# A change to a kernel

A Trainium2 kernel in Tile for eight cores. Each change is traced through the code before it is run; then its result is given, and at the end why.

## The inputs

From the reference program:

~~~python
D_MODEL = 1024
BATCH = 1
SEQ = 1024
DEPTH = 2
RET_HEADS = 4
RET_DK = 128
RET_DV = 256
RET_CHUNK = 128
RET_QK_W = RET_HEADS * RET_DK
RET_V_W = RET_HEADS * RET_DV
DN_HEADS = 8
DN_DK = 128
DN_DV = 128
DN_CHUNK = 64
DN_QK_W = DN_HEADS * DN_DK
DN_V_W = DN_HEADS * DN_DV
CONV_K = 4
CONV_W = 2 * DN_QK_W + DN_V_W
ROPE_BASE = 10000.0
EPS = 1e-6
SPLITS = (RET_QK_W, RET_QK_W, RET_V_W, RET_V_W,
          DN_QK_W, DN_QK_W, DN_V_W, DN_V_W, DN_HEADS, DN_HEADS,
          D_MODEL, D_MODEL)
IN_W = sum(SPLITS)
kernel_name = "hybrid_retention_gated_deltanet_parallel"
_drawn_inputs = setup_float32
def setup_float32(seed: int = 0) -> dict:
    key = jax.random.key(0)
    ks = jax.random.split(key, 12)
    f32 = jnp.float32
    x = jax.random.normal(ks[0], (BATCH, SEQ, D_MODEL), f32)
    norm_gain = 1.0 + 0.02 * jax.random.normal(ks[1], (DEPTH, D_MODEL), f32)
    w_in = jax.random.normal(ks[2], (DEPTH, D_MODEL, IN_W), f32) * D_MODEL ** -0.5
    conv_w = jax.random.normal(ks[3], (DEPTH, CONV_K, CONV_W), f32) * CONV_K ** -0.5
    a_log = jnp.log(jax.random.uniform(ks[4], (DEPTH, DN_HEADS), f32, 1.0, 16.0))
    dt = jnp.exp(jax.random.uniform(ks[5], (DEPTH, DN_HEADS), f32, np.log(1e-3), np.log(1e-1)))
    dt_bias = dt + jnp.log(-jnp.expm1(-dt))
    dn_norm_gain = 1.0 + 0.02 * jax.random.normal(ks[6], (DEPTH, DN_DV), f32)
    w_up_ret = jax.random.normal(ks[7], (DEPTH, RET_V_W, D_MODEL), f32) * RET_V_W ** -0.5
    w_up_dn = jax.random.normal(ks[8], (DEPTH, DN_V_W, D_MODEL), f32) * DN_V_W ** -0.5
    w_out = jax.random.normal(ks[9], (DEPTH, D_MODEL, D_MODEL), f32) * D_MODEL ** -0.5
    final_gain = 1.0 + 0.02 * jax.random.normal(ks[10], (D_MODEL,), f32)
    return {"x": x, "norm_gain": norm_gain, "w_in": w_in, "conv_w": conv_w, "a_log": a_log,
            "dt_bias": dt_bias, "dn_norm_gain": dn_norm_gain, "w_up_ret": w_up_ret,
            "w_up_dn": w_up_dn, "w_out": w_out, "final_gain": final_gain}
def setup_float32(seed=0):
    import zlib
    import numpy as np
    out = dict(_drawn_inputs(seed))
    spreads = {}
    factors = {'dn_norm_gain': 6.295, 'final_gain': 2.92}
    for name, (base, spread) in spreads.items():
        noise = np.random.default_rng([zlib.crc32(name.encode()), seed]).standard_normal(out[name].shape)
        drawn = base * np.exp(spread * noise) if base else spread * noise
        out[name] = __import__('jax').numpy.asarray(drawn.astype(out[name].dtype))
    for name, factor in factors.items():
        out[name] = (out[name] * factor).astype(out[name].dtype)
    return out
def setup_inputs():
    return {k: jnp.asarray(v).astype(jnp.bfloat16) for k, v in setup_float32(0).items()}
~~~

## The kernel

This version passes the check below. Parts that the changes do not touch are left out, as marked.

~~~python
import numpy as np
import ml_dtypes
import concourse.bass as bass
from concourse import mybir
BF = mybir.dt.bfloat16
F32 = mybir.dt.float32
# ... lines 7 to 12 stand in the diff
EPS = 1e-6
GROUP = [list(range(8))]
def input_shard_spec():
    return {"x": (None, ("core_a", "core_b", "hbm"), None)}
def _tables():
    bf = ml_dtypes.bfloat16
    half = 64
    inv = np.power(10000.0, -np.arange(half, dtype=np.float64) / half)
    pos = np.arange(1024, dtype=np.float64)
# ... lines 22 to 24 left out
    rope = np.concatenate([cos, sin], 1).astype(bf)
    eye = np.eye(P)
    rot = np.zeros((P, P))
    for m in range(64):
        rot[m + 64, m] = -1.0
        rot[m, m + 64] = 1.0
    idx = np.arange(P)
    triu = (idx[:, None] <= idx[None, :]).astype(np.float64)
    maskneg = np.where(idx[:, None] <= idx[None, :], 0.0, -30000.0)
# ... lines 34 to 40 stand in the diff
        h = c // 2
        lg = np.log1p(-np.power(2.0, -5.0 - h))
        mr = np.where(idx[:, None] <= idx[None, :], np.exp(-(idx[:, None] + 1.0) * lg), 0.0) * (P ** -0.5)
        kd = np.exp((P - 1 - idx) * lg) * (P ** -0.5)
        gd = np.full(P, np.exp(P * lg))
        qd = np.exp((idx + 1.0) * lg)
        ret.append(np.concatenate([mr, kd[:, None], gd[:, None], qd[:, None]], 1))
    return rope, consts, np.concatenate(ret, 0).astype(np.float32), triu.astype(np.float32)
def kernel(tc, ins, outs):
    nc = tc.nc
    V, S, G, T = nc.vector, nc.scalar, nc.gpsimd, nc.tensor
# ... lines 52 to 57 left out
    w_in = ins["w_in"]
    from contextlib import ExitStack
    with ExitStack() as es:
        cp = es.enter_context(tc.sbuf_pool(name="const", bufs=1))
        wp = es.enter_context(tc.sbuf_pool(name="wts", bufs=1))
        ap = es.enter_context(tc.sbuf_pool(name="act", bufs=1))
        sp = es.enter_context(tc.sbuf_pool(name="small", bufs=2))
        pp = es.enter_context(tc.psum_pool(name="ps", bufs=1))
        def big():
            return pp.tile([P, 512], F32, tag="big", bufs=3, name="big")
        def inv():
            return pp.tile([P, 4, P], F32, tag="inv", bufs=3, name="inv")
# ... lines 70 to 95 stand in the diff
            return t
        gains = []
        W = []
        def load_weights(l):
            w = {}
            w["gn"] = bc(ins["norm_gain"][l, :], D, "gn", "gn")
            w["ba"] = wp.tile([P, 8, 2], BF, tag="wba", name="wba")
            nc.sync.dma_start(out=w["ba"][:, :, 0:1], in_=colslice(l, 7168, 1, pid))
            nc.sync.dma_start(out=w["ba"][:, :, 1:2], in_=colslice(l, 7176, 1, pid))
# ... lines 105 to 107 left out
            sc = sp.tile([P, 2], BF, tag="sc", name="sc")
            nc.sync.dma_start(out=sc[:, 0:1], in_=ins["a_log"][l, bass.ds(pid, 1)].partition_broadcast(P))
            nc.sync.dma_start(out=sc[:, 1:2], in_=ins["dt_bias"][l, bass.ds(pid, 1)].partition_broadcast(P))
            w["sc"] = sc
            cw = sp.tile([P, 3, 4], BF, tag="cw", name="cw")
            for i, off in enumerate((1024, 0, 2048)):
                nc.sync.dma_start(out=cw[:, i, :], in_=ins["conv_w"][l, :, bass.ds(pid * P + off, P)].rearrange("t c -> c t"))
            w["cw"] = cw
            w["rt"] = wp.tile([P, 8, 384], BF, tag="wrt", name="wrt")
            nc.sync.dma_start(out=w["rt"][:, :, 0:P], in_=colslice(l, 0, P, (pid >> 1) * P))
            nc.sync.dma_start(out=w["rt"][:, :, P:2 * P], in_=colslice(l, 512, P, (pid >> 1) * P))
# ... lines 119 to 133 stand in the diff
        rt = cp.tile([P, P + 3], F32, name="rett")
        nc.sync.dma_start(out=rt[:], in_=ret_d[bass.ds(pid * P, P), :])
        triuf = cp.tile([P, P], F32, name="triuf")
        nc.sync.dma_start(out=triuf[:], in_=triu_d[:, :])
        onesf = cp.tile([P, P], F32, name="onesf")
        V.memset(onesf[:], 1.0)
        fgain = cp.tile([P, D], BF, name="fgain")
# ... lines 141 to 157 stand in the diff
                T.transpose(ps[:, i, :], src(i), ident)
            if eng is S:
                S.copy(dst, ps[:])
            else:
# ... lines 162 to 175 stand in the diff
            for i in range(3):
                for t in range(4):
                    V.tensor_scalar(out=dg[:, i, t, :], in0=ident, scalar1=cwf[:, i, t:t + 1], scalar2=None, op0=ALU.mult)
            nega = sp.tile([P, 1], F32, tag="nega", name="nega")
            S.activation(out=nega[:], in_=w["sc"][:, 0:1], func=ACT.Exp)
            V.tensor_scalar(out=nega[:], in0=nega[:], scalar1=-1.0, scalar2=None, op0=ALU.mult)
            dtb = sp.tile([P, 1], F32, tag="dtb", name="dtb")
            V.tensor_copy(dtb[:], w["sc"][:, 1:2])
# ... lines 184 to 190 stand in the diff
            ab = sp.tile([P, 2, 8], F32, tag="ab", name="ab")
            V.scalar_tensor_tensor(out=ab[:], in0=s2[:], scalar=-1.0, in1=s2[:], op0=ALU.mult, op1=ALU.max)
            S.activation(out=ab[:], in_=ab[:], func=ACT.Exp, scale=-1.0)
            S.activation(out=ab[:], in_=ab[:], func=ACT.Ln, bias=1.0)
            spl = sp.tile([P, 2, 8], F32, tag="spl", name="spl")
            V.scalar_tensor_tensor(out=spl[:], in0=s2[:], scalar=0.0, in1=ab[:], op0=ALU.max, op1=ALU.add)
            lnb = sp.tile([P, 8], BF, tag="lnb", name="lnb")
            V.tensor_scalar(out=lnb[:], in0=spl[:, 0, :], scalar1=-1.0, scalar2=None, op0=ALU.mult)
            beta = sp.tile([P, 8], F32, tag="beta", name="beta")
            S.activation(out=beta[:], in_=spl[:, 0, :], func=ACT.Exp, scale=-1.0)
            g = sp.tile([P, 8], F32, tag="g", name="g")
            V.tensor_scalar(out=g[:], in0=spl[:, 1, :], scalar1=nega[:, 0:1], scalar2=None, op0=ALU.mult)
# ... lines 203 to 210 stand in the diff
            gcs = sp.tile([P, 2, 8], F32, tag="gcs", name="gcs")
            V.tensor_copy(gcs[:], pgc[:])
            e1 = sp.tile([P, 8], F32, tag="e1", name="e1")
            S.activation(out=e1[:], in_=gcs[:, 0, :], func=ACT.Exp)
            V.tensor_tensor(out=e1[:], in0=e1[:], in1=beta[:], op=ALU.mult)
            e2 = sp.tile([P, 8], F32, tag="e2", name="e2")
            V.tensor_tensor(out=e2[:], in0=gcs[:, 1, :], in1=gcs[:, 0, :], op=ALU.subtract)
            S.activation(out=e2[:], in_=e2[:], func=ACT.Exp)
            e3 = sp.tile([P, 8], F32, tag="e3", name="e3")
            S.activation(out=e3[:], in_=gcs[:, 1, :], func=ACT.Exp)
            hb = sp.tile([P, 8], F32, tag="hb", name="hb")
            V.tensor_scalar(out=hb[:], in0=beta[:], scalar1=0.5, scalar2=None, op0=ALU.mult)
# ... lines 223 to 257 stand in the diff
            v2 = ap.tile([P, 8, P], BF, tag="v2", name="v2")
            qT = ap.tile([P, D], BF, tag="qT", name="qT")
            for i in range(3):
                for hf in range(2):
# ... lines 262 to 268 stand in the diff
                        V.tensor_copy(raw[:, i, 3 + 512:3 + 1024], ps[:])
                for hf in range(2):
                    ps = big()
                    if i == 1:
                        for t in range(4):
                            T.matmul(ps[:], lhsT=dg[:, i, t, :], rhs=raw[:, i, hf * 512 + t:hf * 512 + t + 512],
                                     start=(t == 0), stop=(t == 3))
                        dst = qT[:, hf * 512:(hf + 1) * 512]
                    else:
                        for j in range(4):
                            n = 4 * hf + j
                            for t in range(4):
                                T.matmul(ps[:, j * P:(j + 1) * P], lhsT=raw[:, i, n * P + t:n * P + t + P],
                                         rhs=dg[:, i, t, :], start=(t == 0), stop=(t == 3))
                        dst = (k2 if i == 0 else v2)[:, 4 * hf:4 * hf + 4, :].rearrange("p a b -> p (a b)")
                    th = ap.tile([P, 512], BF, tag="th", bufs=2, name="th")
                    S.activation(out=th[:], in_=ps[:], func=ACT.Tanh, scale=0.5)
# ... lines 286 to 299 stand in the diff
                    transpose8(lambda n: kh[:, n, :], kT[:], S)
            sqq = ap.tile([P, D], BF, tag="sqq", name="sqq")
            G.tensor_tensor(out=sqq[:], in0=qT[:], in1=qT[:], op=ALU.mult)
# ... lines 303 to 316 stand in the diff
            G.tensor_tensor(out=QI[:, :, 0, :], in0=qT[:].rearrange("p (n t) -> p n t", n=8), in1=EB[:], op=ALU.mult)
            for n in range(8):
                G.tensor_scalar(out=QI[:, n, 1, :], in0=ident, scalar1=e3[:, n:n + 1], scalar2=None, op0=ALU.mult)
            LT = ap.tile([P, 8, P], BF, tag="LT", name="LT")
            for q in range(2):
                ps = inv()
                for j in range(4):
                    n = 4 * q + j
                    T.matmul(ps[:, j, :], lhsT=kT[:, n, :], rhs=kT[:, n, :], start=True, stop=True)
                V.tensor_tensor(out=LT[:, 4 * q:4 * q + 4, :], in0=ps[:], in1=DL[:, 4 * q:4 * q + 4, :], op=ALU.mult)
            for q in range(2):
                ps = inv()
                for j in range(4):
# ... lines 330 to 367 stand in the diff
                    n = 2 * q + j
                    T.matmul(ps[:, 2 * j:2 * j + 2, :], lhsT=X[n // 4][:, n % 4, :], rhs=AK[:, n, :, :], start=True, stop=True)
                S.copy(MN[:, 2 * q:2 * q + 2, :, :].rearrange("p a b c -> p (a b) c"), ps[:])
                ps = inv()
                for j in range(2):
                    n = 2 * q + j
# ... lines 374 to 395 stand in the diff
                for hf in range(2):
                    sl = slice(hf * 512, (hf + 1) * 512)
# ... lines 398 to 404 stand in the diff
                    ta = ap.tile([P, 512], BF, tag="ta", bufs=2, name="ta")
                    G.tensor_tensor(out=ta[:], in0=rqk[:, i, sl], in1=rope_t[:, hf * 512:(hf + 1) * 512], op=ALU.mult)
# ... lines 407 to 419 stand in the diff
            ps = misc([P, 8, P], BF)
# ... lines 421 to 427 stand in the diff
                    n = 4 * q + j
                    T.matmul(ps[:, j * P:(j + 1) * P], lhsT=qkT[:, 1, n * P:(n + 1) * P], rhs=qkT[:, 0, n * P:(n + 1) * P],
# ... lines 430 to 442 stand in the diff
                    Rn = ap.tile([P, P], BF, tag="Rst", bufs=2, name="Rst")
                    if n == 0:
                        V.tensor_copy(Rn[:], pS[:])
                    else:
# ... lines 447 to 531 stand in the diff
~~~

## The check

Each version is built for the chip and then run in the instruction-level simulator with its race detector on. The run must end, and the outputs must be finite and agree with the reference within bounds. A version can fail by a data race, a semaphore race, a deadlock, NaN or inf, wrong values, a read of memory that it has not written, or a refusal by the build. The simulator fills memory that was never written with NaN and refuses most reads of bytes that still belong to an earlier tile. Tile gives a tile its slot at its first write; tiles of one tag take their slots in the order in which the code first writes them, while other ready work may be reordered; a deadlock over slots is found when the kernel is built.

## Change 1, to the kernel above

~~~diff
--- before.py
+++ after.py
@@ -7,6 +7,7 @@
 ACT = mybir.ActivationFunctionType
 ALU = mybir.AluOpType
 AX = mybir.AxisListType
+NWB = 9
 P = 128
 NCH = 8
 D = 1024
@@ -34,7 +35,8 @@
     lv = []
     for m in (1, 2, 4, 8, 16, 32, 64):
         bi, bj = idx[:, None] // m, idx[None, :] // m
-        lv.append(np.where((bi == bj + 1) & (bi % 2 == 1), -1.0, 0.0))
+        full = np.where((bi == bj + 1) & (bi % 2 == 1), -1.0, 0.0)
+        lv.append(full.reshape(P, 64 // m, 2, m)[:, :, 0, :].reshape(P, 64))
     consts = np.concatenate([eye, rot, triu, maskneg, np.ones((P, P))] + lv, 1).astype(bf)
     ret = []
     for c in range(8):
@@ -70,26 +72,22 @@
         def misc(shape=None, dt=F32):
             return pp.tile(shape or [P, 512], dt, tag="misc", bufs=2, name="misc")
         xres = cp.tile([P, D], F32, name="xres")
-        xb = ap.tile([P, D], BF, tag="h", name="xb")
+        xb = ap.tile([P, D], BF, tag="sqq", name="xb")
         nc.sync.dma_start(out=xb[:], in_=ins["x"][0, :, :])
-        cst = cp.tile([P, 12 * P], BF, name="cst")
+        cst = cp.tile([P, 5 * P + 7 * 64], BF, name="cst")
         nc.sync.dma_start(out=cst[:], in_=const_d[:, :])
         ident = cst[:, 0:P]
         rotm = cst[:, P:2 * P]
         triu = cst[:, 2 * P:3 * P]
         maskneg = cst[:, 3 * P:4 * P]
         ones = cst[:, 4 * P:5 * P]
-        lvl = [cst[:, (5 + i) * P:(6 + i) * P] for i in range(7)]
+        lvl = [cst[:, 5 * P + i * 64:5 * P + (i + 1) * 64] for i in range(7)]
         neghalf = cp.tile([P, 8], F32, name="neghalf")
         V.memset(neghalf[:], -0.5)
         def rsqrt(out, in_, n):
             G.tensor_tensor(out=out, in0=in_, in1=neghalf[:, 0:n], op=ALU.pow)
         def colslice(l, off, n, dyn):
             return w_in[l, :, bass.ds(dyn + off, n)].rearrange("(kt p) c -> p kt c", p=P)
-        def wload(tag, shape, src, name):
-            t = wp.tile(shape, BF, tag=tag, bufs=4, name=name)
-            nc.sync.dma_start(out=t[:], in_=src)
-            return t
         def bc(src_1d, n, name, tag):
             t = sp.tile([P, n], BF, tag=tag, bufs=1, name=name)
             nc.sync.dma_start(out=t[:], in_=src_1d.partition_broadcast(P))
@@ -119,15 +117,16 @@
             nc.sync.dma_start(out=w["rt"][:, :, 2 * P:3 * P], in_=colslice(l, 1024, P, pid * P))
             w["dg"] = bc(ins["dn_norm_gain"][l, :], P, "dg", "dg")
             return w
+        def wload(src, c, name):
+            t = wp.tile([P, 8, 512], BF, tag="ww", bufs=NWB, name=name)
+            nc.sync.dma_start(out=t[:], in_=src[:, c * 512:(c + 1) * 512].rearrange("(kt p) c -> p kt c", p=P))
+            return t
         def load_weights2(l, w):
-            kt = lambda a: a.rearrange("(kt p) c -> p kt c", p=P)
-            w["rz"] = wload("wrz", [P, 8, D], kt(w_in[l, :, 2048:3072]), "wrz")
-            w["dz"] = wload("wrz", [P, 8, D], kt(w_in[l, :, 6144:7168]), "wdz")
-            w["gr"] = wload("wrz", [P, 8, D], kt(w_in[l, :, 7184:8208]), "wgr")
-            w["gd"] = wload("wrz", [P, 8, D], kt(w_in[l, :, 8208:9232]), "wgd")
-            w["ur"] = wload("wrz", [P, 8, D], kt(ins["w_up_ret"][l, :, :]), "wur")
-            w["ud"] = wload("wrz", [P, 8, D], kt(ins["w_up_dn"][l, :, :]), "wud")
-            w["o"] = wload("wrz", [P, 8, D], kt(ins["w_out"][l, :, :]), "wo")
+            for key, src in (("rz", w_in[l, :, 2048:3072]), ("dz", w_in[l, :, 6144:7168]),
+                             ("gr", w_in[l, :, 7184:8208]), ("gd", w_in[l, :, 8208:9232]),
+                             ("ur", ins["w_up_ret"][l, :, :]), ("ud", ins["w_up_dn"][l, :, :]),
+                             ("o", ins["w_out"][l, :, :])):
+                w[key] = [wload(src, c, "w" + key) for c in range(2)]
         W.append(load_weights(0))
         rope_t = cp.tile([P, 2 * D], BF, name="rope")
         nc.sync.dma_start(out=rope_t[:], in_=rope_d[:, :])
@@ -141,17 +140,22 @@
         nc.sync.dma_start(out=fgain[:], in_=ins["final_gain"][:].partition_broadcast(P))
         load_weights2(0, W[0])
         V.tensor_copy(xres[:], xb[:])
-        def norm_tokens(gain, out_dt, name):
+        PM = [[cp.tile([P, 4, P], BF, name=f"PM{m}_{q}") for q in range(2)] for m in range(6)]
+        for m in range(6):
+            for q in range(2):
+                G.memset(PM[m][q][:], 0.0)
+        def norm_scale():
             junk = ap.tile([P, D], BF, tag="sqq", name="junk")
-            ss = sp.tile([P, 1], F32, tag="ss", name="ss")
-            S.activation(out=junk[:], in_=xres[:], func=ACT.Square, accum_out=ss[:])
+            ss = sp.tile([P, 2], F32, tag="ss", name="ss")
+            S.activation(out=junk[:, 0:640], in_=xres[:, 0:640], func=ACT.Square, accum_out=ss[:, 0:1])
+            V.scalar_tensor_tensor(out=junk[:, 640:D], in0=xres[:, 640:D], scalar=1.0, in1=xres[:, 640:D],
+                                   op0=ALU.mult, op1=ALU.mult, accum_out=ss[:, 1:2])
             m = sp.tile([P, 1], F32, tag="ms", name="ms")
-            V.tensor_scalar(out=m[:], in0=ss[:], scalar1=1.0 / D, scalar2=EPS, op0=ALU.mult, op1=ALU.add)
+            V.tensor_scalar(out=m[:], in0=ss[:, 0:1], scalar1=ss[:, 1:2], scalar2=1.0 / D, op0=ALU.add, op1=ALU.mult)
+            V.tensor_scalar(out=m[:], in0=m[:], scalar1=EPS, scalar2=None, op0=ALU.add)
             r = sp.tile([P, 1], F32, tag="rs", name="rs")
             rsqrt(r[:], m[:], 1)
-            h = ap.tile([P, D], out_dt, tag="h", name=name)
-            V.scalar_tensor_tensor(out=h[:], in0=xres[:], scalar=r[:, 0:1], in1=gain[:], op0=ALU.mult, op1=ALU.mult)
-            return h
+            return r
         def transpose8(src, dst, eng):
             ps = misc([P, 8, P], BF)
             for i in range(8):
@@ -162,14 +166,29 @@
                 V.tensor_copy(dst, ps[:])
         for l in range(2):
             w = W[l]
-            h = norm_tokens(w["gn"], BF, "h")
-            hT = ap.tile([P, 8, P], BF, tag="hT", name="hT")
-            transpose8(lambda i: h[:, i * P:(i + 1) * P], hT[:], S)
-            hA = ap.tile([P, 8, 8, P], BF, tag="hA", name="hA")
-            with tc.collective(replica_groups=GROUP, shared_outs=[hA[:]], sems=1, stream="ag") as cc:
-                (rs_,) = cc.sems
-                inc = cc.remote_dma_broadcast_einops(hA[:], hT[:], remote_sem=rs_, repeat="R p k t -> S p R k t")
-                cc.wait_inc(rs_, inc, acquire=[hA[:]])
+            r = norm_scale()
+            hT = []
+            hA = []
+            for c in range(2):
+                h = ap.tile([P, 512], BF, tag="h", bufs=2, name="h")
+                V.scalar_tensor_tensor(out=h[:], in0=xres[:, c * 512:(c + 1) * 512], scalar=r[:, 0:1],
+                                       in1=w["gn"][:, c * 512:(c + 1) * 512], op0=ALU.mult, op1=ALU.mult)
+                ht = ap.tile([P, 4, P], BF, tag=f"hT{c}", name="hT")
+                ps = misc([P, 4, P], BF)
+                for i in range(4):
+                    T.transpose(ps[:, i, :], h[:, i * P:(i + 1) * P], ident)
+                S.copy(ht[:], ps[:])
+                hT.append(ht)
+                ha = ap.tile([P, 8, 4, P], BF, tag=f"hA{c}", name="hA")
+                with tc.collective(replica_groups=GROUP, shared_outs=[ha[:]], sems=1, stream=f"ag{c}") as cc:
+                    (rs_,) = cc.sems
+                    inc = cc.remote_dma_broadcast_einops(ha[:], ht[:], remote_sem=rs_, repeat="R p k t -> S p R k t")
+                    cc.wait_inc(rs_, inc, acquire=[ha[:]])
+                hA.append(ha)
+            def hcol(n, kt):
+                return hA[kt // 4][:, n, kt % 4, :]
+            def hrow(hf, kt):
+                return hA[kt // 4][:, 4 * hf:4 * hf + 4, kt % 4, :]
             dg = ap.tile([P, 3, 4, P], BF, tag="diag", name="diag")
             cwf = sp.tile([P, 3, 4], F32, tag="cwf", name="cwf")
             V.tensor_copy(cwf[:], w["cw"][:])
@@ -184,7 +203,7 @@
             pba = misc([P, 8, 2])
             for n in range(8):
                 for kt in range(8):
-                    T.matmul(pba[:, n, :], lhsT=hA[:, n, kt, :], rhs=w["ba"][:, kt, :], start=(kt == 0), stop=(kt == 7))
+                    T.matmul(pba[:, n, :], lhsT=hcol(n, kt), rhs=w["ba"][:, kt, :], start=(kt == 0), stop=(kt == 7))
             s2 = sp.tile([P, 2, 8], F32, tag="s2", name="s2")
             V.tensor_scalar(out=s2[:, 0, :], in0=pba[:, :, 0], scalar1=-1.0, scalar2=None, op0=ALU.mult)
             V.tensor_scalar(out=s2[:, 1, :], in0=pba[:, :, 1], scalar1=dtb[:, 0:1], scalar2=None, op0=ALU.add)
@@ -203,8 +222,6 @@
             gh = sp.tile([P, 2, 8], BF, tag="gh", name="gh")
             V.tensor_copy(gh[:, 0, :], g[:])
             V.tensor_tensor(out=gh[:, 1, :], in0=g[:], in1=gh[:, 0, :], op=ALU.subtract)
-            ngh = sp.tile([P, 2, 8], BF, tag="ngh", name="ngh")
-            V.tensor_scalar(out=ngh[:], in0=gh[:], scalar1=-1.0, scalar2=None, op0=ALU.mult)
             pgc = misc([P, 2, 8])
             T.matmul(pgc[:, 0, :], lhsT=triuf[:], rhs=g[:], start=True, stop=True)
             T.matmul(pgc[:, 1, :], lhsT=onesf[:], rhs=g[:], start=True, stop=True)
@@ -223,35 +240,28 @@
             EB = ap.tile([P, 8, P], BF, tag="EB", name="EB")
             DD = ap.tile([P, 8, P], BF, tag="DD", name="DD")
             DL = ap.tile([P, 8, P], BF, tag="DL", name="DL")
+            ngc = sp.tile([P, 8], F32, tag="ngc", name="ngc")
+            V.tensor_scalar(out=ngc[:], in0=gcs[:, 0, :], scalar1=-1.0, scalar2=None, op0=ALU.mult)
             for q in range(2):
                 pd = inv()
                 for j in range(4):
                     n = 4 * q + j
                     for hl in range(2):
                         T.matmul(pd[:, j, :], lhsT=gh[:, hl, n:n + 1].to_broadcast([P, P]), rhs=triu,
-                                 start=(hl == 0), stop=(hl == 1))
+                                 start=(j == 0 and hl == 0), stop=(j == 3 and hl == 1), skip_group_check=True)
                 S.activation(out=EB[:, 4 * q:4 * q + 4, :], in_=pd[:], func=ACT.Exp)
-                pd2 = inv()
-                for j in range(4):
-                    n = 4 * q + j
-                    for hl in range(2):
-                        T.matmul(pd2[:, j, :], lhsT=gh[:, hl, n:n + 1].to_broadcast([P, P]), rhs=triu,
-                                 start=(hl == 0), stop=False)
-                        T.matmul(pd2[:, j, :], lhsT=triu, rhs=ngh[:, hl, n:n + 1].to_broadcast([P, P]),
-                                 start=False, stop=False)
-                    T.matmul(pd2[:, j, :], lhsT=ident, rhs=maskneg, start=False, stop=True)
-                S.activation(out=DD[:, 4 * q:4 * q + 4, :], in_=pd2[:], func=ACT.Exp)
-                pd3 = inv()
-                for j in range(4):
-                    n = 4 * q + j
-                    for hl in range(2):
-                        T.matmul(pd3[:, j, :], lhsT=gh[:, hl, n:n + 1].to_broadcast([P, P]), rhs=triu,
-                                 start=(hl == 0), stop=False)
-                        T.matmul(pd3[:, j, :], lhsT=triu, rhs=ngh[:, hl, n:n + 1].to_broadcast([P, P]),
-                                 start=False, stop=False)
-                    T.matmul(pd3[:, j, :], lhsT=lnb[:, n:n + 1].to_broadcast([P, P]), rhs=ident, start=False, stop=False)
-                    T.matmul(pd3[:, j, :], lhsT=ident, rhs=maskneg, start=False, stop=True)
-                S.activation(out=DL[:, 4 * q:4 * q + 4, :], in_=pd3[:], func=ACT.Exp)
+                T.matmul(pd[:], lhsT=ident, rhs=maskneg.unsqueeze(1).to_broadcast([P, 4, P]), start=False, stop=True,
+                         skip_group_check=True)
+                for j in range(4):
+                    n = 4 * q + j
+                    S.activation(out=DD[:, n, :], in_=pd[:, j, :], func=ACT.Exp, bias=ngc[:, n:n + 1])
+                for j in range(4):
+                    n = 4 * q + j
+                    T.matmul(pd[:, j, :], lhsT=lnb[:, n:n + 1].to_broadcast([P, P]), rhs=ident, start=False, stop=True,
+                             skip_group_check=True)
+                for j in range(4):
+                    n = 4 * q + j
+                    S.activation(out=DL[:, n, :], in_=pd[:, j, :], func=ACT.Exp, bias=ngc[:, n:n + 1])
             raw = ap.tile([P, 3, D + 4], BF, tag="raw", name="raw")
             V.memset(raw[:, :, 0:3], 0.0)
             k2 = ap.tile([P, 8, P], BF, tag="k2", name="k2")
@@ -262,7 +272,7 @@
                     ps = big()
                     for kt in range(8):
                         T.matmul(ps[:], lhsT=w["dn"][:, kt, i * P:(i + 1) * P],
-                                 rhs=hA[:, 4 * hf:4 * hf + 4, kt, :], start=(kt == 0), stop=(kt == 7))
+                                 rhs=hrow(hf, kt), start=(kt == 0), stop=(kt == 7))
                     if hf == 0:
                         S.copy(raw[:, i, 3:3 + 512], ps[:])
                     else:
@@ -286,14 +296,14 @@
                     V.scalar_tensor_tensor(out=dst, in0=th[:], scalar=1.0, in1=ps[:],
                                            op0=ALU.add, op1=ALU.mult)
                 if i == 0:
-                    sq = ap.tile([P, 8, P], BF, tag="sq", name="sq")
+                    sq = ap.tile([P, 8, P], BF, tag="sqq", name="sq")
                     V.tensor_tensor(out=sq[:], in0=k2[:], in1=k2[:], op=ALU.mult)
                     kss = sp.tile([P, 8], F32, tag="kss", name="kss")
                     V.tensor_reduce(out=kss[:], in_=sq[:], axis=AX.X, op=ALU.add)
                     V.tensor_scalar(out=kss[:], in0=kss[:], scalar1=4 * EPS, scalar2=None, op0=ALU.add)
                     rk = sp.tile([P, 8], F32, tag="rk", name="rk")
                     rsqrt(rk[:], kss[:], 8)
-                    kh = ap.tile([P, 8, P], BF, tag="kh", name="kh")
+                    kh = k2
                     for n in range(8):
                         V.tensor_scalar(out=kh[:, n, :], in0=k2[:, n, :], scalar1=rk[:, n:n + 1], scalar2=None, op0=ALU.mult)
                     kT = ap.tile([P, 8, P], BF, tag="kT", name="kT")
@@ -303,14 +313,13 @@
             pq = misc([P, 8])
             for n in range(8):
                 T.matmul(pq[:, n:n + 1], lhsT=sqq[:, n * P:(n + 1) * P], rhs=ones[:, 0:1], start=True, stop=True)
-            rq = sp.tile([P, 8], F32, tag="rq", name="rq")
-            V.tensor_scalar(out=rq[:], in0=pq[:], scalar1=4 * EPS, scalar2=float(P), op0=ALU.add, op1=ALU.mult)
-            rsqrt(rq[:], rq[:], 8)
+            cq = sp.tile([P, 8], F32, tag="cq", name="cq")
+            V.tensor_scalar(out=cq[:], in0=pq[:], scalar1=4 * EPS, scalar2=4.0 * P * EPS, op0=ALU.add, op1=ALU.mult)
             kbe = ap.tile([P, 8, P], BF, tag="kbe", name="kbe")
             AK = ap.tile([P, 8, 2, P], BF, tag="AK", name="AK")
-            bv = ap.tile([P, 8, P], BF, tag="bv", name="bv")
-            for n in range(8):
-                G.tensor_scalar(out=kbe[:, n, :], in0=kh[:, n, :], scalar1=e1[:, n:n + 1], scalar2=None, op0=ALU.mult)
+            bv = v2
+            for n in range(8):
+                V.tensor_scalar(out=kbe[:, n, :], in0=kh[:, n, :], scalar1=e1[:, n:n + 1], scalar2=None, op0=ALU.mult)
                 G.tensor_scalar(out=AK[:, n, 1, :], in0=kh[:, n, :], scalar1=e2[:, n:n + 1], scalar2=None, op0=ALU.mult)
                 G.tensor_scalar(out=bv[:, n, :], in0=v2[:, n, :], scalar1=hb[:, n:n + 1], scalar2=None, op0=ALU.mult)
             QI = ap.tile([P, 8, 2, P], BF, tag="QI", name="QI")
@@ -330,38 +339,47 @@
                     n = 4 * q + j
                     T.matmul(ps[:, j, :], lhsT=kT[:, n, :], rhs=qT[:, n * P:(n + 1) * P], start=True, stop=True)
                 V.tensor_tensor(out=AK[:, 4 * q:4 * q + 4, 0, :], in0=ps[:], in1=DD[:, 4 * q:4 * q + 4, :], op=ALU.mult)
-            X = [None, None]
-            Y = [None, None]
-            for m in range(7):
-                Pm = [None, None]
+            X = [ap.tile([P, 4, P], BF, tag=f"X{q}", name="X") for q in range(2)]
+            Y = [ap.tile([P, 4, P], BF, tag=f"Y{q}", name="Y") for q in range(2)]
+            for q in range(2):
+                G.tensor_copy(X[q][:], ident.unsqueeze(1).to_broadcast([P, 4, P]))
+                G.tensor_copy(Y[q][:], ident.unsqueeze(1).to_broadcast([P, 4, P]))
+            def half(t, m, odd):
+                return t[:].rearrange("p n (b two m) -> p n b two m", two=2, m=m)[:, :, :, odd, :]
+            for lv in range(7):
+                m = 1 << lv
+                last = lv == 6
+                Pm = []
                 for q in range(2):
-                    ps = inv()
+                    ps = inv()[:].rearrange("p n c -> p (n c)")[:, 0:256].rearrange("p (n c) -> p n c", n=4)
                     for j in range(4):
-                        n = 4 * q + j
-                        T.matmul(ps[:, j, :], lhsT=LT[:, n, :], rhs=ident if m == 0 else X[q][:, j, :], start=True, stop=True)
-                    Pm[q] = ap.tile([P, 4, P], BF, tag=f"Pm{q}", bufs=2, name="Pm")
-                    V.tensor_tensor(out=Pm[q][:], in0=ps[:], in1=lvl[m].unsqueeze(1).to_broadcast([P, 4, P]), op=ALU.mult)
+                        T.matmul(ps[:, j, :], lhsT=LT[:, 4 * q + j, :], rhs=half(X[q], m, 0)[:, j, :, :], start=True, stop=True)
+                    mk = lvl[lv].unsqueeze(1).to_broadcast([P, 4, 64])
+                    if last:
+                        pm = ap.tile([P, 4, 64], BF, tag=f"PL{q}", name="PL")
+                        V.tensor_tensor(out=pm[:], in0=ps, in1=mk, op=ALU.mult)
+                        pe = pm[:]
+                    else:
+                        pm = PM[lv][q]
+                        pe = half(pm, m, 0)
+                        V.tensor_tensor(out=pe, in0=ps.rearrange("p n (b m) -> p n b m", m=m),
+                                        in1=mk.rearrange("p n (b m) -> p n b m", m=m), op=ALU.mult)
+                    Pm.append((pm, pe))
                 for q in range(2):
-                    nX = ap.tile([P, 4, P], BF, tag=f"X{q}", bufs=2, name="X")
-                    ps = inv()
+                    pm, pe = Pm[q]
+                    ps = inv()[:].rearrange("p n c -> p (n c)")[:, 0:256].rearrange("p (n c) -> p n c", n=4)
                     for j in range(4):
-                        yy = ident if m == 0 else Y[q][:, j, :]
-                        xx = ident if m == 0 else X[q][:, j, :]
-                        T.matmul(ps[:, j, :], lhsT=yy, rhs=Pm[q][:, j, :], start=True, stop=False)
-                        T.matmul(ps[:, j, :], lhsT=ident, rhs=xx, start=False, stop=True)
-                    S.copy(nX[:], ps[:])
-                    if m < 6:
-                        nY = ap.tile([P, 4, P], BF, tag=f"Y{q}", bufs=2, name="Y")
-                        ps = inv()
+                        T.matmul(ps[:, j, :], lhsT=Y[q][:, j, :], rhs=pe[:, j], start=True, stop=False)
+                        T.matmul(ps[:, j, :], lhsT=ident, rhs=half(X[q], m, 0)[:, j, :, :], start=False, stop=True)
+                    S.copy(half(X[q], m, 0), ps.rearrange("p n (b m) -> p n b m", m=m))
+                    if not last:
+                        ps = inv()[:].rearrange("p n c -> p (n c)")[:, 0:256].rearrange("p (n c) -> p n c", n=4)
                         for j in range(4):
-                            yy = ident if m == 0 else Y[q][:, j, :]
-                            T.matmul(ps[:, j, :], lhsT=Pm[q][:, j, :], rhs=yy, start=True, stop=False)
-                            T.matmul(ps[:, j, :], lhsT=ident, rhs=yy, start=False, stop=True)
-                        V.tensor_copy(nY[:], ps[:]) if q == 0 else S.copy(nY[:], ps[:])
-                        Y[q] = nY
-                    X[q] = nX
+                            T.matmul(ps[:, j, :], lhsT=pm[:, j, :], rhs=half(Y[q], m, 1)[:, j, :, :], start=True, stop=True)
+                        V.tensor_tensor(out=half(Y[q], m, 1), in0=half(Y[q], m, 1),
+                                        in1=ps.rearrange("p n (b m) -> p n b m", m=m), op=ALU.add)
             MN = ap.tile([P, 8, 2, P], BF, tag="MN", name="MN")
-            QA = ap.tile([P, 8, 2, P], BF, tag="QA", name="QA")
+            QA = QI
             for q in range(4):
                 ps = inv()
                 for j in range(2):
@@ -374,22 +392,34 @@
                     T.matmul(ps[:, 2 * j:2 * j + 2, :], lhsT=kbe[:, n, :], rhs=MN[:, n, :, :], start=True, stop=True)
                 V.tensor_tensor(out=QA[:, 2 * q:2 * q + 2, :, :].rearrange("p a b c -> p (a b) c"),
                                 in0=QI[:, 2 * q:2 * q + 2, :, :].rearrange("p a b c -> p (a b) c"), in1=ps[:], op=ALU.subtract)
-            osend = ap.tile([P, 8, 2, P], BF, tag="osend", name="osend")
+            ods = ap.tile([P, 8, P], BF, tag="k2", name="ods")
+            oss = sp.tile([P, 8], F32, tag="oss", name="oss")
+            ofs = sp.tile([P, 8], F32, tag="ofs", name="ofs")
             Sp = None
             for n in range(8):
+                if n < 7:
+                    pS = inv()[:, 0, :]
+                    T.matmul(pS, lhsT=MN[:, n, 1, :], rhs=bv[:, n, :], start=True, stop=(n == 0))
+                    if n:
+                        T.matmul(pS, lhsT=QA[:, n, 1, :], rhs=Sp[:], start=False, stop=True)
+                    Sn = ap.tile([P, P], BF, tag="Sst", bufs=2, name="Sst")
+                    V.tensor_copy(Sn[:], pS)
                 po = misc([P, P])
                 T.matmul(po[:], lhsT=MN[:, n, 0, :], rhs=bv[:, n, :], start=True, stop=(n == 0))
                 if n:
                     T.matmul(po[:], lhsT=QA[:, n, 0, :], rhs=Sp[:], start=False, stop=True)
-                S.mul(osend[:, n, 1, :], po[:], rq[:, n:n + 1])
-                if n < 7:
-                    pS = misc([P, P])
-                    T.matmul(pS[:], lhsT=MN[:, n, 1, :], rhs=bv[:, n, :], start=True, stop=(n == 0))
-                    if n:
-                        T.matmul(pS[:], lhsT=QA[:, n, 1, :], rhs=Sp[:], start=False, stop=True)
-                    Sn = ap.tile([P, P], BF, tag="Sst", bufs=2, name="Sst")
-                    V.tensor_copy(Sn[:], pS[:])
-                    Sp = Sn
+                oj = ap.tile([P, P], BF, tag="oj", bufs=2, name="oj")
+                S.activation(out=oj[:], in_=po[:], func=ACT.Square, accum_out=oss[:, n:n + 1])
+                V.tensor_scalar(out=ofs[:, n:n + 1], in0=oss[:, n:n + 1], scalar1=4.0 / P, scalar2=cq[:, n:n + 1],
+                                op0=ALU.mult, op1=ALU.add)
+                rsqrt(ofs[:, n:n + 1], ofs[:, n:n + 1], 1)
+                S.mul(ods[:, n, :], po[:], ofs[:, n:n + 1])
+                Sp = Sn
+            od = ap.tile([P, 8, P], BF, tag="qT", name="od")
+            with tc.collective(replica_groups=GROUP, shared_outs=[od[:]], sems=1, stream="ad") as cc:
+                (rs_,) = cc.sems
+                inc = cc.remote_dma_broadcast_einops(od[:], ods[:], remote_sem=rs_, rearrange="R P S F -> S P R F")
+                cc.wait_inc(rs_, inc, acquire=[od[:]])
             rqk = ap.tile([P, 2, D], BF, tag="raw", name="rqk")
             qkT = ap.tile([P, 2, D], BF, tag="qkT", name="qkT")
             for i in range(2):
@@ -398,7 +428,7 @@
                     ps = big()
                     for kt in range(8):
                         T.matmul(ps[:], lhsT=w["rt"][:, kt, i * P:(i + 1) * P],
-                                 rhs=hA[:, 4 * hf:4 * hf + 4, kt, :], start=(kt == 0), stop=(kt == 7))
+                                 rhs=hrow(hf, kt), start=(kt == 0), stop=(kt == 7))
                     S.copy(rqk[:, i, sl], ps[:])
                     ps2 = big()
                     T.matmul(ps2[:], lhsT=rotm, rhs=rqk[:, i, sl], start=True, stop=True)
@@ -407,13 +437,13 @@
                     tb = ap.tile([P, 512], BF, tag="tb", bufs=2, name="tb")
                     V.tensor_tensor(out=tb[:], in0=ps2[:], in1=rope_t[:, D + hf * 512:D + (hf + 1) * 512], op=ALU.mult)
                     G.tensor_tensor(out=qkT[:, i, sl], in0=ta[:], in1=tb[:], op=ALU.add)
-            rv = ap.tile([P, 8, P], BF, tag="v2", name="rv")
+            rv = ap.tile([P, 8, P], BF, tag="diag", name="rv")
             for q in range(2):
                 ps = big()
                 for j in range(4):
                     n = 4 * q + j
                     for kt in range(8):
-                        T.matmul(ps[:, j * P:(j + 1) * P], lhsT=hA[:, n, kt, :], rhs=w["rt"][:, kt, 2 * P:3 * P],
+                        T.matmul(ps[:, j * P:(j + 1) * P], lhsT=hcol(n, kt), rhs=w["rt"][:, kt, 2 * P:3 * P],
                                  start=(kt == 0), stop=(kt == 7))
                 S.copy(rv[:, 4 * q:4 * q + 4, :].rearrange("p a b -> p (a b)"), ps[:])
             rkd = ap.tile([P, 8, P], BF, tag="EB", name="rkd")
@@ -421,7 +451,7 @@
             for n in range(8):
                 T.transpose(ps[:, n, :], qkT[:, 1, n * P:(n + 1) * P], ident)
             S.mul(rkd[:], ps[:], rt[:, P:P + 1])
-            sc = ap.tile([P, 8, P], BF, tag="k2", name="rsc")
+            sc = ap.tile([P, 8, P], BF, tag="DL", name="rsc")
             for q in range(2):
                 ps = big()
                 for j in range(4):
@@ -430,13 +460,16 @@
                              start=True, stop=True)
                 V.tensor_tensor(out=sc[:, 4 * q:4 * q + 4, :], in0=ps[:].rearrange("p (a b) -> p a b", a=4),
                                 in1=rt[:, 0:P].unsqueeze(1).to_broadcast([P, 4, P]), op=ALU.mult)
+            ors = ap.tile([P, 8, 70], F32, tag="ors", name="ors")
+            orsb = ors[:].bitcast(BF)
             Rp = None
             for n in range(8):
                 po = misc([P, P])
                 T.matmul(po[:], lhsT=sc[:, n, :], rhs=rv[:, n, :], start=True, stop=(n == 0))
                 if n:
                     T.matmul(po[:], lhsT=qkT[:, 0, n * P:(n + 1) * P], rhs=Rp[:], start=False, stop=True)
-                S.mul(osend[:, n, 0, :], po[:], rt[:, P + 2:P + 3])
+                S.mul(orsb[:, n, 0:P], po[:], rt[:, P + 2:P + 3])
+                V.bn_stats(out=ors[:, n, 64:70], in_=orsb[:, n, 0:P])
                 if n < 7:
                     pS = misc([P, P])
                     T.matmul(pS[:], lhsT=rkd[:, n, :], rhs=rv[:, n, :], start=True, stop=True)
@@ -447,85 +480,96 @@
                         V.scalar_tensor_tensor(out=Rn[:], in0=Rp[:], scalar=rt[:, P + 1:P + 2], in1=pS[:],
                                                op0=ALU.mult, op1=ALU.add)
                     Rp = Rn
-            def tokproj(wt, c0):
+            orr = ap.tile([P, 8, 70], F32, tag="orr", name="orr")
+            with tc.collective(replica_groups=GROUP, shared_outs=[orr[:]], sems=1, stream="ar") as cc:
+                (rs_,) = cc.sems
+                inc = cc.remote_dma_broadcast_einops(orr[:], ors[:], remote_sem=rs_, rearrange="R P S F -> S P R F")
+                cc.wait_inc(rs_, inc, acquire=[orr[:]])
+            orrb = orr[:].bitcast(BF)
+            def tokproj(wt):
                 ps = big()
                 for kt in range(8):
-                    T.matmul(ps[:], lhsT=hT[:, kt, :], rhs=wt[:, kt, c0:c0 + 512], start=(kt == 0), stop=(kt == 7))
+                    T.matmul(ps[:], lhsT=hT[kt // 4][:, kt % 4, :], rhs=wt[:, kt, :], start=(kt == 0), stop=(kt == 7))
                 return ps
             zs = ap.tile([P, 2, D], BF, tag="zs", name="zs")
             for i, key in enumerate(("rz", "dz")):
                 for c in range(2):
-                    ps = tokproj(w[key], c * 512)
-                    tz = ap.tile([P, 512], BF, tag="tz", bufs=2, name="tz")
+                    ps = tokproj(w[key][c])
+                    tz = ap.tile([P, 512], BF, tag="th", bufs=2, name="tz")
                     S.activation(out=tz[:], in_=ps[:], func=ACT.Tanh, scale=0.5)
                     V.scalar_tensor_tensor(out=zs[:, i, c * 512:(c + 1) * 512], in0=tz[:], scalar=1.0, in1=ps[:],
                                            op0=ALU.add, op1=ALU.mult)
             G.tensor_tensor(out=zs[:, 1, :].rearrange("p (a b) -> p a b", a=8), in0=zs[:, 1, :].rearrange("p (a b) -> p a b", a=8),
                             in1=w["dg"][:].unsqueeze(1).to_broadcast([P, 8, P]), op=ALU.mult)
             tg = ap.tile([P, 2, D], BF, tag="tg", name="tg")
-            for c in range(4):
-                ps = tokproj(w["gr" if c < 2 else "gd"], (c % 2) * 512)
-                S.activation(out=tg[:, c // 2, (c % 2) * 512:(c % 2 + 1) * 512], in_=ps[:], func=ACT.Tanh, scale=0.5)
+            for i, key in enumerate(("gr", "gd")):
+                for c in range(2):
+                    ps = tokproj(w[key][c])
+                    S.activation(out=tg[:, i, c * 512:(c + 1) * 512], in_=ps[:], func=ACT.Tanh, scale=0.5)
             if l == 0:
                 W.append(load_weights(1))
-            orc = ap.tile([P, 8, 2, P], BF, tag="AK", name="orc")
-            with tc.collective(replica_groups=GROUP, shared_outs=[orc[:]], sems=1, stream="aa") as cc:
-                (rs_,) = cc.sems
-                inc = cc.remote_dma_broadcast_einops(orc[:].rearrange("p r a f -> p r (a f)"), osend[:].rearrange("p r a f -> p r (a f)"),
-                                                     remote_sem=rs_, rearrange="R P S F -> S P R F")
-                cc.wait_inc(rs_, inc, acquire=[orc[:]])
-            st = sp.tile([P, 4, 2, 6], F32, tag="st", name="st")
+                load_weights2(1, W[1])
             mv = sp.tile([P, 4, 2], F32, tag="mv", name="mv")
             for hh in range(4):
-                for b in range(2):
-                    V.bn_stats(out=st[:, hh, b, :], in_=orc[:, 2 * hh + b, 0, :])
-                V.bn_aggr(out=mv[:, hh, :], in_=st[:, hh, :, :].rearrange("p a b -> p (a b)"))
+                V.bn_aggr(out=mv[:, hh, :], in_=orr[:, 2 * hh:2 * hh + 2, 64:70])
             rr = sp.tile([P, 4], F32, tag="rr", name="rr")
             V.tensor_scalar(out=rr[:], in0=mv[:, :, 1], scalar1=EPS, scalar2=4.0, op0=ALU.add, op1=ALU.mult)
             rsqrt(rr[:], rr[:], 4)
-            og = ap.tile([P, 2, 8, P], BF, tag="QA", name="og")
+            og = [ap.tile([P, 8, P], BF, tag="kbe", name="ogr"), ap.tile([P, 8, P], BF, tag="kT", name="ogd")]
             for hh in range(4):
-                V.tensor_scalar(out=og[:, 0, 2 * hh:2 * hh + 2, :], in0=orc[:, 2 * hh:2 * hh + 2, 0, :],
+                V.tensor_scalar(out=og[0][:, 2 * hh:2 * hh + 2, :], in0=orrb[:, 2 * hh:2 * hh + 2, 0:P],
                                 scalar1=mv[:, hh, 0:1], scalar2=rr[:, hh:hh + 1], op0=ALU.subtract, op1=ALU.mult)
-            V.tensor_tensor(out=og[:, 0, :, :], in0=og[:, 0, :, :], in1=zs[:, 0, :].rearrange("p (a b) -> p a b", a=8), op=ALU.mult)
-            osq = ap.tile([P, 8, P], BF, tag="sq", name="osq")
-            V.tensor_tensor(out=osq[:], in0=orc[:, :, 1, :], in1=orc[:, :, 1, :], op=ALU.mult)
-            dss = sp.tile([P, 8], F32, tag="dss", name="dss")
-            V.tensor_reduce(out=dss[:], in_=osq[:], axis=AX.X, op=ALU.add)
-            V.tensor_scalar(out=dss[:], in0=dss[:], scalar1=4.0 / P, scalar2=4.0 * EPS, op0=ALU.mult, op1=ALU.add)
-            rsqrt(dss[:], dss[:], 8)
-            for hh in range(8):
-                V.scalar_tensor_tensor(out=og[:, 1, hh, :], in0=orc[:, hh, 1, :], scalar=dss[:, hh:hh + 1],
-                                       in1=zs[:, 1, hh * P:(hh + 1) * P], op0=ALU.mult, op1=ALU.mult)
-            ogT = ap.tile([P, 2, 8, P], BF, tag="MN", name="ogT")
-            for i in range(2):
-                transpose8(lambda a: og[:, i, a, :], ogT[:, i, :, :], S)
-            yb = ap.tile([P, D], BF, tag="sqq", name="yb")
+            V.tensor_tensor(out=og[0][:], in0=og[0][:], in1=zs[:, 0, :].rearrange("p (a b) -> p a b", a=8), op=ALU.mult)
+            yr = ap.tile([P, D], BF, tag="DL", name="yr")
+            yb = ap.tile([P, D], BF, tag="DD", name="yb")
+            def up(i, key, hook):
+                gT = []
+                for c in range(2):
+                    ps = misc([P, 4, P], BF)
+                    for a in range(4):
+                        T.transpose(ps[:, a, :], og[i][:, 4 * c + a, :], ident)
+                    t = ap.tile([P, 4, P], BF, tag=f"ogT{c}", name="ogT")
+                    S.copy(t[:], ps[:])
+                    gT.append(t)
+                for c in range(2):
+                    ps = big()
+                    for kt in range(8):
+                        T.matmul(ps[:], lhsT=gT[kt // 4][:, kt % 4, :], rhs=w[key][c][:, kt, :], start=(kt == 0), stop=(kt == 7))
+                    hook(c, ps)
+            def hook_r(c, ps):
+                sl = slice(c * 512, (c + 1) * 512)
+                V.scalar_tensor_tensor(out=yr[:, sl], in0=tg[:, 0, sl], scalar=1.0, in1=ps[:], op0=ALU.add, op1=ALU.mult)
+            up(0, "ur", hook_r)
+            for c in range(2):
+                V.tensor_tensor(out=og[1][:, 4 * c:4 * c + 4, :], in0=od[:, 4 * c:4 * c + 4, :],
+                                in1=zs[:, 1, c * 512:(c + 1) * 512].rearrange("p (a b) -> p a b", a=4), op=ALU.mult)
+            yT = []
+            def hook_d(c, ps):
+                sl = slice(c * 512, (c + 1) * 512)
+                V.scalar_tensor_tensor(out=yb[:, sl], in0=tg[:, 1, sl], scalar=1.0, in1=ps[:], op0=ALU.add, op1=ALU.mult)
+                V.tensor_tensor(out=yb[:, sl], in0=yb[:, sl], in1=yr[:, sl], op=ALU.add)
+                pt = misc([P, 4, P], BF)
+                for a in range(4):
+                    T.transpose(pt[:, a, :], yb[:, (4 * c + a) * P:(4 * c + a + 1) * P], ident)
+                t = ap.tile([P, 4, P], BF, tag=f"PL{c}", name="yT")
+                S.copy(t[:], pt[:])
+                yT.append(t)
+            up(1, "ud", hook_d)
+            pso = [big(), big()]
+            for kt in range(8):
+                for c in range(2):
+                    T.matmul(pso[c][:], lhsT=yT[kt // 4][:, kt % 4, :], rhs=w["o"][c][:, kt, :], start=(kt == 0), stop=(kt == 7))
             for c in range(2):
                 sl = slice(c * 512, (c + 1) * 512)
-                parts = []
-                for i, key in enumerate(("ur", "ud")):
-                    ps = big()
-                    for kt in range(8):
-                        T.matmul(ps[:], lhsT=ogT[:, i, kt, :], rhs=w[key][:, kt, sl], start=(kt == 0), stop=(kt == 7))
-                    yp = ap.tile([P, 512], BF, tag=f"yp{i}", bufs=2, name="yp")
-                    V.scalar_tensor_tensor(out=yp[:], in0=tg[:, i, sl], scalar=1.0, in1=ps[:], op0=ALU.add, op1=ALU.mult)
-                    parts.append(yp)
-                V.tensor_tensor(out=yb[:, sl], in0=parts[0][:], in1=parts[1][:], op=ALU.add)
-            yT = ap.tile([P, 8, P], BF, tag="LT", name="yT")
-            transpose8(lambda a: yb[:, a * P:(a + 1) * P], yT[:], S)
-            for c in range(2):
-                sl = slice(c * 512, (c + 1) * 512)
-                ps = big()
-                for kt in range(8):
-                    T.matmul(ps[:], lhsT=yT[:, kt, :], rhs=w["o"][:, kt, sl], start=(kt == 0), stop=(kt == 7))
-                V.scalar_tensor_tensor(out=xres[:, sl], in0=ps[:], scalar=0.5, in1=xres[:, sl], op0=ALU.mult, op1=ALU.add)
-            if l == 0:
-                load_weights2(1, W[1])
-        hf_ = norm_tokens(fgain, BF, "hf")
-        fA = ap.tile([P, 8, D], BF, tag="hA", name="fA")
-        with tc.collective(replica_groups=GROUP, shared_outs=[fA[:]], sems=1, stream="fin") as cc:
-            (rs_,) = cc.sems
-            inc = cc.remote_dma_broadcast_einops(fA[:], hf_[:], remote_sem=rs_, repeat="R p f -> S p R f")
-            cc.wait_inc(rs_, inc, acquire=[fA[:]])
-        nc.sync.dma_start(out=outs[0][0, :, :].rearrange("(r p) f -> p r f", r=8), in_=fA[:])
+                V.scalar_tensor_tensor(out=xres[:, sl], in0=pso[c][:], scalar=0.5, in1=xres[:, sl], op0=ALU.mult, op1=ALU.add)
+        r = norm_scale()
+        for c in range(2):
+            sl = slice(c * 512, (c + 1) * 512)
+            hf_ = ap.tile([P, 512], BF, tag="h", bufs=2, name="hf")
+            V.scalar_tensor_tensor(out=hf_[:], in0=xres[:, sl], scalar=r[:, 0:1], in1=fgain[:, sl], op0=ALU.mult, op1=ALU.mult)
+            fA = ap.tile([P, 8, 512], BF, tag=f"hA{c}", name="fA")
+            with tc.collective(replica_groups=GROUP, shared_outs=[fA[:]], sems=1, stream=f"fin{c}") as cc:
+                (rs_,) = cc.sems
+                inc = cc.remote_dma_broadcast_einops(fA[:], hf_[:], remote_sem=rs_, repeat="R p f -> S p R f")
+                cc.wait_inc(rs_, inc, acquire=[fA[:]])
+            nc.sync.dma_start(out=outs[0][0, :, sl].rearrange("(r p) f -> p r f", r=8), in_=fA[:])
~~~

### Trace

**Step 1. The hunks in order.**
- `NWB = 9`. The level masks keep only even column blocks, [128, 64] each. `cst` becomes 5·128+7·64 wide.
- `xb` moves to tag `sqq`. The weight ring becomes tag `ww`, halves [P,8,512], 9 slots, 14 tiles a layer.
- Twelve `PM` tiles are zeroed on GpSimd. The norm's square sum is split between ScalarE and VectorE.
- `hT` and `hA` split in two, with streams `ag0` and `ag1`.
- EB, DD and DL come from one PSUM tile `pd`; `ngc` is an activation bias.
- `sq` goes to tag `sqq`; `kh = k2`, `bv = v2`, `QA = QI` are in place; `cq` replaces `rq`.
- The inverse works on half columns, with X and Y updated in place.
- The delta loop puts `pS` in `inv`, norms locally, and sends `ods` into `od` (tag `qT`), stream `ad`.
- Retention goes through `ors` and `orr`, 70 fp32 with bn statistics, stream `ar`.
- The tail uses retagged tiles (`kbe`, `kT`, `DL`, `DD`, `PL`, `ogT`); the final broadcast comes in halves. `load_weights2(1, ...)` moves ahead of `up`.

**Step 2. Does SBUF still hold everything?** Bytes per partition, rounded to 32.
- const: 4096+2176+32+4096+544+512+512+2048+12288 = 26304.
- wts: 32+6144 (`dn`, width inferred from its three P slices)+6144+9·8192 = 86048.
- act: sqq 2048, h 2048, hT 2048, hA 16384, diag 3072, EB/DD/DL 6144, raw 6176, k2/v2/qT 6144, th 2048, kT/kbe 4096, AK/QI 8192, LT 2048, X/Y 4096, PL 2048, MN 4096, Sst/oj 1024, qkT 4096, ta/tb 4096, ors/orr 4480, Rst 512, zs/tg 8192, ogT 2048 = 95136.
- small: gn and dg 2304, the rest 2·1056 = 2112, so 4416.

The sum is 211904. The Trainium skill's SBUF page gives about 208 KiB usable, 212992. The same addition for the old version gives about 212224, so the new one is smaller. PSUM stays 3+3+2 = 8 banks.

**Step 3. Can the weight ring lock?** Tile k needs the release of tile k−9. Tiles 0–8 are rz0 to ur0. Tile 9 (ur1) needs rz0, read by `tokproj`, which needs `hT` and no later weight. Tile 13 (o1) needs tile 4 (gr0), also read by `tokproj`. Tile 14 (layer 1 rz0) needs tile 5. Tile 18 (gr0) needs tile 9, whose readers come later in the code, in `up`. Those readers need tiles 8 to 11 only, all earlier in the ring. Tile 22 needs tile 13, read by the `pso` matmuls. Tile 23 needs tile 14, a layer 1 reader. The chain always points to an earlier ring tile. Readers of `gn`, `dg`, `wba`, `wrt` and `dn` all precede `load_weights(1)`. There is no cycle.

**Step 4. The norm.** ScalarE covers 0:640, VectorE 640:1024, with separate `ss` columns. `m=(ss0+ss1)/D`, then EPS is added. VectorE's `accum_out` is taken as the sum. The Trainium skill does not spell out this reduction for `scalar_tensor_tensor`, so a little doubt stays.

**Step 5. Does one `start` suffice for `pd`?** j=0, hl=0 clears the bank's bits. hl=1 adds. At j=1, hl=0 has no start, finds clear bits and overwrites, and j=3 does the same. That is the PSUM page's idiom for disjoint columns. The mask matmul (4·128 = 512 columns, one bank) adds, since all bits are set. EB is read before it, and Tile tracks that pair across engines. Each later `lnb` matmul also has `start=False` and adds.

Values: `pd[p,c]` = gc_c, and bias `ngc[p]` = −gc_p. The old `triu` by `ngh` product gave −gc_p as well. `lnb` gives lnb_c in both. Masked entries sit near −30000 and Exp gives 0. The hi/lo residue against fp32 `gcs` is of order 1e-4 to 1e-3 in the exponent, which is harmless.

**Step 6. Does the halved inverse compute the same thing?** The old mask is nonzero only for odd row block bi and column block bj = bi−1, which is even. For m=1, `half(X,1,0)` is columns 0,2,…,126, 64 of them, and the mask slice `[:, :, 0, :]` takes the same. For m=8 there are 8 blocks with step 16, agreeing. For m=64 there is one block of 64, and `PL` holds it.

X: only even columns gain YᵀPm, and X is added through `ident`. Y: PmᵀY has rows in even blocks and columns in odd blocks, since Y is block diagonal. `half(Y, m, 1)` covers them. The full `pm` is the stationary operand there. Its odd columns come from `G.memset(PM...)`, and nothing writes them later, layer 1 included. Level 6 skips Y, so six `PM` levels are enough. X's update reads the old Y before Y changes in the code; Tile tracks that WAR. Free patterns have at most three dims, and VectorE has one PSUM input.

**Step 7. Are the aliases safe?** `sq` is formed from unnormalised `k2`, then `k2` is scaled, then `kT`, `kbe` and `AK` read it. `bv` scales v2 once per chunk, before the loop. `QA` writes exactly the elements of `QI` it reads. `ods` on `k2` begins after the readers of `kh`. `od` on `qT` follows `sqq`, QI and the AK product. `rv` on `diag` follows the convolution, `rsc` on `DL` follows `LT`, `yr` follows `rsc`, and `yb` on `DD` follows AK. `xb` is read by the `xres` copy before `junk`. Each of these tags' first writes and last reads run in code order.

**Step 8. Delta loop and norm.** n=0: `pS`, Sn in slot 0, `po` without Sp. n=1: `pS` reads slot 0, Sn goes to slot 1, `po` reads slot 0. n=2: slot 0 is reused after both n=1 reads. n=7: no `pS`; `po` reads state 6, and `Sp = Sn` only rebinds an old name.

Does dropping `rq` change the epsilon? Old: o = po·rq with 1/rq² = (pq+4ε)P, then 1/sqrt(4·mean(o²)+4ε). Dividing through by rq gives po/sqrt(4/P·Σpo² + 4εP(pq+4ε)). `cq` is exactly that last term.

**Step 9. Retention packet.** 128 bf16 fill fp32 words 0–63, and `bn_stats` fills 64–69. All 70 words are written for every n before the send. Pairs of finite bf16 are finite as fp32. `bn_aggr` now takes [P,2,6] with row step 70 instead of flattened 12; the Trainium skill does not say whether the builder accepts it. The count of elements is the same.

**Step 10. Collectives and tail.** `od` and `orr` use `R P S F -> S P R F` with matching shapes. Receivers are named in `shared_outs` and acquired by `wait_inc`, with one stream and semaphore for each. All cores issue them in the same order. `ogT0` is reused in `up(1)` after `up(0)`'s matmuls. `misc` in `up(1)` goes transposes 0, 1, then `pt` 0, 1, each drained by a ScalarE copy. The two `pso` banks accumulate separately, out of three `big` slots. `fA` is 8192 bytes, the size of `hA{c}`. GpSimd touches no PSUM.

**Step 11. Weighing.** No fault was followed to a failure. The riskiest access is the full `pm` as stationary operand, closed by `G.memset(PM[m][q][:], 0.0)`; next is `pd` with a single start, closed by the bit rule. What remains open is builder acceptance of the strided `bn_aggr` input and of `accum_out` on `scalar_tensor_tensor`, plus the unprinted handshake inside the collectives. The forecast is a pass.

Verdict before the run: it passes the check (chance of passing: 84 in 100).

### Result

The version passed the check.

## Why change 1 passed

A near version produced NaN or inf:

~~~text
concourse.bass_interp.WorkerFailure: Worker process crashed during simulation: 1 (exit code 1), 2 (exit code 1), 3 (exit code 1), 4 (exit code 1), 5 (exit code 1), 6 (exit code 1), 7 (exit code 1), 8 (exit code 1)
Worker 1 raised bass_rust.NonfiniteError: unnamed has 4 nonfinite elements, 0.048828125%
(The other workers' errors are in this exception's `raised`, and on stderr.)
~~~

From that version to this one:

~~~diff
--- before.py
+++ after.py
@@ -249,5 +249,5 @@
                     for hl in range(2):
                         T.matmul(pd[:, j, :], lhsT=gh[:, hl, n:n + 1].to_broadcast([P, P]), rhs=triu,
-                                 start=(hl == 0), stop=(hl == 1))
+                                 start=(j == 0 and hl == 0), stop=(j == 3 and hl == 1), skip_group_check=True)
                 S.activation(out=EB[:, 4 * q:4 * q + 4, :], in_=pd[:], func=ACT.Exp)
                 T.matmul(pd[:], lhsT=ident, rhs=maskneg.unsqueeze(1).to_broadcast([P, 4, P]), start=False, stop=True,
~~~

The riskiest place is `pd`, one bank accumulated into across three stages. The PSUM page gives the rule: a matmul with start clears `has_written` bits over the whole 2 KiB bank in the quadrants written. Without start it adds where the bit is set and overwrites where it is clear.

`start=(j == 0 and hl == 0)` clears once. The later j find clear bits, overwrite, then add, so all 512 columns are marked when the `maskneg` matmul adds.

The near version had `start=(hl == 0)`, four clears per tile. After j=3 only its 128 columns are marked. EB is still right, since data survives. The mask matmul then replaces j=0 to 2 by 0 or -30000. `bias=ngc[:, n:n + 1]` is -gc_p, positive because gc_p is a negative sum, and nothing cancels it: for j=0 to 2, unmasked, DD holds exp(-gc_p) and DL holds exp(lnb_c - gc_p), which can be very large.

The message names no instruction. 4 elements at 0.048828125% make 8192, the size of a [128, 64] product in the inverse, so the overflow was likely met there, fed by DL through `LT`.

The passing kernel before the change also used `start=(hl == 0)`, but finished each j's group before the next start, and `pd2` and `pd3` were separate tiles. Chip behaviour: not run.

The trace in hindsight. The forecast was right. Step 5 decided it: one clear, overwrite on clear bits, then the mask and `lnb` matmuls add. The space sum recounts to 211904, and the old total to 212224.

Step 4 took the `accum_out` sum on a guess, and step 9 left the `bn_aggr` input with row step 70 open; the pass settles that the builder accepts both and that values agree. The `dn` width in step 2 and the handshake inside the collectives rested on unprinted code.

To carry over. When a finished PSUM group is later accumulated onto by another matmul without start, count every start issued in that bank since, because each clears the bits of all its columns in the quadrants written.
